# A change to a kernel

A Trainium2 kernel in Tile for eight cores. Each change is traced through the code before it is run; then its result is given, and at the end why.

## The inputs

From the reference program:

~~~python
D_MODEL = 1024
BATCH = 1
SEQ = 512
DEPTH = 2
CTX_LEN = 256
GRID_W = 64
N_BRANCH = 3
BRANCH_W = D_MODEL // 2
RET_HEADS = 4
RET_DK = BRANCH_W // RET_HEADS
DIFF_HEADS = 4
DIFF_DV = BRANCH_W // DIFF_HEADS
DIFF_DQK = DIFF_DV // 2
MLP_GROUPS = 4
MLP_GW = BRANCH_W // MLP_GROUPS
CHUNK = 128
RET_CHUNK = 128
Q_BLOCK = 128
ROPE_BASE = 10000.0
EPS = 1e-6
KV_SIZES = (BRANCH_W, BRANCH_W, BRANCH_W, BRANCH_W)
REST_SIZES = (BRANCH_W,) * 7 + (N_BRANCH * D_MODEL,)
IN_SIZES = KV_SIZES + REST_SIZES
KV_COLS = 4 * BRANCH_W
IN_COLS = KV_COLS + 7 * BRANCH_W + N_BRANCH * D_MODEL
kernel_name = "hybrid_retention_gmlp_diffattn_prefix_dit"
_drawn_inputs = setup_float32
def setup_float32(seed: int = 0) -> dict:
    key = jax.random.key(0)
    ks = jax.random.split(key, 16)
    f32 = jnp.float32
    nrm = jax.random.normal
    x = nrm(ks[0], (BATCH, SEQ, D_MODEL), f32)
    c = nrm(ks[1], (BATCH, D_MODEL), f32)
    ctx = nrm(ks[2], (BATCH, CTX_LEN, D_MODEL), f32)
    c_ctx = nrm(ks[3], (D_MODEL,), f32)
    w_mod = nrm(ks[4], (DEPTH, D_MODEL, 3 * D_MODEL), f32) * (0.5 * D_MODEL ** -0.5)
    b_mod = 0.02 * nrm(ks[5], (DEPTH, 3 * D_MODEL), f32)
    g_pre = 1.0 + 0.05 * nrm(ks[6], (DEPTH, D_MODEL), f32)
    g_post = 1.0 + 0.05 * nrm(ks[7], (DEPTH, D_MODEL), f32)
    w_in = nrm(ks[8], (DEPTH, D_MODEL, IN_COLS), f32) * (D_MODEL ** -0.5)
    base = jnp.log(2.0 ** (5.0 + jnp.arange(RET_HEADS, dtype=f32)) - 1.0)
    ret_decay_logit = base[None, None, :] + 0.1 * nrm(ks[9], (DEPTH, 2, RET_HEADS), f32)
    mlp_w_s = nrm(ks[10], (DEPTH, MLP_GROUPS, CHUNK, CHUNK), f32) * (CHUNK ** -0.5)
    mlp_b_s = 1.0 + 0.1 * nrm(ks[11], (DEPTH, MLP_GROUPS, CHUNK), f32)
    diff_lambda_q = 0.1 * nrm(ks[12], (DEPTH, 2, DIFF_DQK), f32)
    diff_lambda_k = 0.1 * nrm(ks[13], (DEPTH, 2, DIFF_DQK), f32)
    w_branch_out = nrm(ks[14], (DEPTH, N_BRANCH, BRANCH_W, D_MODEL), f32) * (BRANCH_W ** -0.5)
    w_out = nrm(ks[15], (DEPTH, D_MODEL, D_MODEL), f32) * (D_MODEL ** -0.5)
    return {"x": x, "c": c, "ctx": ctx, "c_ctx": c_ctx, "w_mod": w_mod, "b_mod": b_mod,
            "g_pre": g_pre, "g_post": g_post, "w_in": w_in, "ret_decay_logit": ret_decay_logit,
            "mlp_w_s": mlp_w_s, "mlp_b_s": mlp_b_s, "diff_lambda_q": diff_lambda_q,
            "diff_lambda_k": diff_lambda_k, "w_branch_out": w_branch_out, "w_out": w_out}
def setup_float32(seed=0):
    import zlib
    import numpy as np
    out = dict(_drawn_inputs(seed))
    spreads = {}
    factors = {'g_post': 2.762, 'diff_lambda_q': 2.672, 'diff_lambda_k': 8.0}
    for name, (base, spread) in spreads.items():
        noise = np.random.default_rng([zlib.crc32(name.encode()), seed]).standard_normal(out[name].shape)
        drawn = base * np.exp(spread * noise) if base else spread * noise
        out[name] = __import__('jax').numpy.asarray(drawn.astype(out[name].dtype))
    for name, factor in factors.items():
        out[name] = (out[name] * factor).astype(out[name].dtype)
    return out
def setup_inputs():
    return {k: jnp.asarray(v).astype(jnp.bfloat16) for k, v in setup_float32(0).items()}
~~~

## The kernel

This version passes the check below. Parts that the changes do not touch are left out, as marked.

~~~python
import math
import numpy as np
import ml_dtypes
import concourse.bass as bass
from concourse import mybir
from concourse.kernels.custom_comms.operand import get_peer_info
from concourse.libnrt import ArmIdentity
from concourse.replica_groups import logical_to_physical_core_id
BF = mybir.dt.bfloat16
F32 = mybir.dt.float32
ACT = mybir.ActivationFunctionType
OP = mybir.AluOpType
AX = mybir.AxisListType
# ... lines 14 to 33 left out
    rope = np.zeros((2, 128, 4, 384), np.float32)
    rope[:, :, 0, 256:] = 1.0
    rope[:, :, 2, 256:] = 1.0
    sv = np.zeros((2, 128, 8), np.float32)
# ... lines 38 to 43 left out
        sv[s] = np.array([s, 1 - s, 256 + 128 * s, 512 - 128 * s, 128 + 384 * s, 640 - 384 * s, 0, 0])
# ... lines 45 to 49 left out
    diff = (np.arange(256)[None, :] - i[:, None]).astype(np.float32)
    bf = ml_dtypes.bfloat16
    return rope.reshape(2, 128, -1).astype(bf), sv, mats.astype(bf), diff
def kernel(tc, ins, outs):
    nc = tc.nc
    rope_np, sv_np, mats_np, diff_np = _tables()
    rope_d = nc.inline_tensor(rope_np, name="rope_tab")
    sv_d = nc.inline_tensor(sv_np, name="s_tab")
    mats_d = nc.inline_tensor(mats_np, name="mat_tab")
    diff_d = nc.inline_tensor(diff_np, name="diff_tab")
    V, S, G, T = nc.vector, nc.scalar, nc.gpsimd, nc.tensor
# ... lines 61 to 69 left out
    ):
# ... lines 71 to 80 left out
        with tc.manual_schedule(engines={mybir.EngineType.PE, mybir.EngineType.DVE, mybir.EngineType.Activation, mybir.EngineType.Pool, mybir.EngineType.SP}), tc.collective(replica_groups=GROUPS, shared_outs=shared, sems=13) as cc:
            (sem_mod0, sem_mod1, sem_kv0, sem_kv1, sem_st0, sem_st1,
# ... lines 83 to 90 left out
            def group_send(src_of, dst_of, sem):
                for arm, lg, pa in arms():
                    near, far, fmask = [], [], 0
                    for qd in range(4):
                        p = pa(2 * qd + (lg & 1))
                        info = get_peer_info(arm.pa, p)
                        piece = ([src_of(qd)], [bass.Dst(dst_of(lg >> 1), rid=p.rid, pnc=p.pnc, write_sem=sem.sem)])
# ... lines 98 to 120 left out
            def final_fill():
                for arm, lg, pa in arms():
                    if lg:
                        p = pa(lg)
                        for sem in (sem_f0, sem_f1):
                            for _ in range(4):
                                cc.remote_sem_update(sem, pid=p.pnc, routing_id=p.rid, dma_engine_mask=0xFFFF)
            wm = {}
            def load_wm(l):
                wm[l] = wp.tile([128, 8, 384], BF, name="wm", tag="wm")
# ... lines 131 to 171 stand in the diff
                                      reason="few loads in flight")
                chain.append(ins_)
# ... lines 174 to 181 stand in the diff
                wv[l] = wp.tile([128, 8, 2, 128], BF, name="w_v", tag="w_v", bufs=1)
                load_blk(wv[l][:, :, 0, :], l, "rv")
                load_blk(wv[l][:, :, 1, :], l, "dv")
# ... lines 185 to 190 stand in the diff
                for b in ("mu", "mg"):
                    wqk[l][b] = wp.tile([128, 8, 128], BF, name=f"w_{b}", tag=f"w_{b}", bufs=1)
# ... lines 193 to 198 left out
            def load_out(l):
                wbo[l], wou[l] = [], []
                for b in range(3):
                    t = wp.tile([128, 4, 1024], BF, name=f"w_bo{b}", tag=f"w_bo{b}", bufs=1)
                    for h in range(2):
                        throttled(nc.sync.dma_start(
                            out=t[:, 2 * h:2 * h + 2, :],
                            in_=ins["w_branch_out"][l, b].rearrange("(k p) c -> p k c", p=128)[:, 2 * h:2 * h + 2, :]))
                    wbo[l].append(t)
                t = wp.tile([128, 8, 1024], BF, name="w_out", tag="w_out", bufs=1)
                for h in range(4):
                    throttled(nc.sync.dma_start(
# ... lines 211 to 222 stand in the diff
            V.memset(warm[:], 0.0)
            lns = cp.tile([128, 1], F32, name="lns")
            LNS = math.log(128.0 ** -0.5)
            SCL = 128.0 ** -0.5
# ... lines 227 to 231 left out
            def keep_warm(n):
                pw = pp.tile([128, 256], F32, name="pj", tag="pj")
                for _ in range(n):
                    T.matmul(pw[:], lhsT=warm[:, 0:128], rhs=warm[:], start=True, stop=True)
# ... lines 236 to 240 left out
            V.tensor_tensor(labs[:], lab[:], lgx[:], OP.max)
# ... lines 242 to 254 stand in the diff
            V.tensor_scalar(csb[:], cs[:], 0.5, None, OP.mult)
            psc_ = pp.tile([128, 64], BF, name="pj", tag="pj")
            T.transpose(psc_[:, 0:16], csb[:], ident[0:16, 0:16])
            scT = cp.tile([128, 16], BF, name="scT")
# ... lines 259 to 261 left out
            psg_ = pp.tile([128, 64], BF, name="pj", tag="pj")
            T.transpose(psg_[:, 0:38], grow[0:38, :], ident[0:38, 0:38])
            gT = cp.tile([128, 38], F32, name="gT")
            V.tensor_copy(gT[:], psg_[:, 0:38])
# ... lines 266 to 277 stand in the diff
                mv = modall[l][:].rearrange("p r (j v) -> p (r j) v", v=2)
                g = cp.tile([128, 2, 8], F32, name=f"gsx{l}")
# ... lines 280 to 283 left out
            def post_gain(l, mv):
                gg = cp.tile([128, 2, 8], F32, name=f"ggc{l}")
# ... lines 286 to 311 stand in the diff
                sc = cp.tile([128, 16], F32, name=f"msc{l}")
                def col(i):
                    return sc[:, i:i + 1]
# ... lines 315 to 328 left out
                yield
                for jt in range(2):
                    w1 = tp.tile([128, 256], F32, name="mw", tag="mw")
# ... lines 332 to 348 stand in the diff
            rs0 = cp.tile([128, 4], F32, name="rs0")
            for t in (0, 1, 2):
                jk = ap.tile([128, 1024], F32, name="z", tag="z") if t == 1 else ap.tile([128, 1024], BF, name="junk", tag="xnf")
                if t == 1:
                    V.scalar_tensor_tensor(jk[:], xt[:, t, :], 1.0, xt[:, t, :], OP.mult, OP.mult, accum_out=ss0[:, t:t + 1])
                else:
                    S.activation(jk[:], xt[:, t, :], ACT.Square, accum_out=ss0[:, t:t + 1])
            for t in range(3):
                V.tensor_scalar(rs0[:, t:t + 1], ss0[:, t:t + 1], 1.0 / 1024, EPS, OP.mult, OP.add)
# ... lines 358 to 381 stand in the diff
                dprod = tp.tile([128, 256], F32, name="mw", tag="mw")
                G.tensor_tensor(dprod[:], dlam[:, 0, :], dlam[:, 1, :], OP.mult)
                dsum = cp.tile([128, 4], F32, name="dsum")
                V.tensor_reduce(dsum[:], dprod[:].rearrange("p (a b) -> p a b", b=64), AX.X, OP.add)
                dexp = cp.tile([128, 4], F32, name="dexp")
                S.activation(dexp[:], dsum[:], ACT.Exp)
                for l in range(2):
                    V.scalar_tensor_tensor(lam[:, l:l + 1], dexp[:, 2 * l:2 * l + 1], lam_init[l], dexp[:, 2 * l + 1:2 * l + 2], OP.add, OP.subtract)
                yield
            wsT = cp.tile([128, 2, 128], BF, name="wsT")
            def spatial():
                psw = pp.tile([128, 2, 128], BF, name="pj", tag="pj")
                for l in range(2):
# ... lines 395 to 401 stand in the diff
                    while tasks and len(active) < window:
                        active.append(tasks.pop(0))
                    for g in list(active):
                        try:
# ... lines 406 to 418 stand in the diff
                nt = ntile[l]
                kvo = ap.tile([128, 1536], BF, name=f"kvo{l}", tag="kvo")
                rqT = ap.tile([128, 384], BF, name=f"rqT{l}", tag="rqT")
                dqT = ap.tile([128, 384], BF, name=f"dqT{l}", tag="dqT")
                sg = ap.tile([128, 3, 256], BF, name=f"sg{l}", tag="sg")
                mvb = ap.tile([128, 3, 128], BF, name=f"mvb{l}", tag="mvb")
                st = ap.tile([128, nt, 6], F32, name=f"st{l}")
                osend = ap.tile([128, 4, 3, ntok[l]], BF, name=f"osend{l}", tag="osend")
                gsend = ap.tile([128, 4, 6, ntok[l]], BF, name=f"gsend{l}", tag="gsend")
                def proj(ps_, wk, ctx, k0=0, k1=8):
                    n = 384 if ctx else 256
                    for k in range(k0, k1):
                        T.matmul(ps_[:, 0:n], lhsT=wk(k), rhs=h[:, k, 0:n], start=(k == 0), stop=(k == 7))
# ... lines 432 to 446 stand in the diff
                def values(t):
                    ps_ = pp.tile([128, 256], F32, name="pj", tag="pj")
# ... lines 449 to 471 stand in the diff
                    yield
                def spread(fn, src, dst, br):
                    fn(dst[:, :, br, 0:64], src[:, 0:256].rearrange("p (a b) -> p a b", a=4), 0)
                    if full:
# ... lines 476 to 494 stand in the diff
                    j = kt % 3
                    rsrc[kt] = (buf[:, j * 128:(j + 1) * 128], buf[:, 768 + 256 * j:896 + 256 * j],
                                buf[:, 384 + j * 128:512 + j * 128], buf[:, 896 + 256 * j:1024 + 256 * j])
                ret_c1, ret_c2 = 1.0 / (128 * 0.25), EPS / 0.25
                on = ap.tile([128, 2, 3, 128], BF, name=f"on{l}", tag="on")
                rss = ap.tile([128, 12], F32, name=f"rss{l}", tag="rss")
                A = ap.tile([128, 6, 256], BF, name=f"A{l}", tag="A")
                Ac = ap.tile([128, 2, 128], BF, name="Ac") if full else None
                def ret_own():
# ... lines 504 to 532 stand in the diff
                    V.tensor_scalar(rss[:, 3 + t:4 + t], rss[:, t:t + 1], ret_c1, ret_c2, OP.mult, OP.add)
                    rsqrt(rss[:, 6 + t:7 + t], rss[:, 3 + t:4 + t], 1)
                    yield
                    V.scalar_tensor_tensor(on[:, 0, t, :], ps_[:], rss[:, 6 + t:7 + t], sg[:, t, 0:128], OP.mult, OP.mult)
# ... lines 537 to 539 left out
                def diff(t):
                    nk = 384 if t < 2 else 128
# ... lines 542 to 558 stand in the diff
                    V.tensor_tensor(pm[0][:, :, 0:nk], pm[0][:, :, 0:nk], pm[1][:, :, 0:nk], OP.subtract)
                    V.tensor_scalar(c(6), c(2), c(2), dc2, OP.mult, OP.mult)
                    yield
                    pst = pp.tile([128, 6, 128], BF, name="pj", tag="pj")
                    kts = list(range(6)) if t < 2 else [2, 5]
# ... lines 564 to 575 stand in the diff
                    V.tensor_scalar(c(8), c(7), dc1, c(6), OP.mult, OP.add)
# ... lines 577 to 581 left out
                def mix():
# ... lines 583 to 589 left out
                    yield
                    pss = pp.tile([128, 384], F32, name="pj", tag="pj")
# ... lines 592 to 597 stand in the diff
                    spread(lambda d, s_, i: V.scalar_tensor_tensor(
                        d, s_, 0.5, ug[:, 256 * i:256 * i + (128 if i else 256)].rearrange("p (a b) -> p a b", a=4), OP.mult, OP.mult),
                        spb, osend, 1)
# ... lines 601 to 614 stand in the diff
                        for t in range(nt):
                            T.transpose(pst[:, t * 128:(t + 1) * 128], on[:, i, t, :], ident)
                        if i:
# ... lines 618 to 637 stand in the diff
                n = ntok[l]
                yT = ap.tile([128, 2, 4, n], BF, name=f"yT{l}", tag="yT")
                P = ap.tile([128, 8, 384], BF, name=f"P{l}", tag="hT")[:].rearrange("p k t -> p (k t)")[:, 0:24 * n].rearrange("p (a b t) -> p a b t", a=4, b=6)
# ... lines 641 to 645 left out
                                two = pp.tile([128, 2, 512], F32, name="sc", tag="sc", bufs=2)
                            ps_ = two[:, b % 2, 0:4 * n].rearrange("p (c t) -> p c t", c=4)
                        else:
                            ps_ = pp.tile([128, 4, n], F32, name="pj", tag="pj")[:]
# ... lines 650 to 659 left out
                for hf in (0, 1):
                    pv = P[:, 2 * hf:2 * hf + 2].rearrange("p a b t -> p (a b t)")
                    V.tensor_tensor(pv, pv, grecv[l][:, 2 * hf:2 * hf + 2].rearrange("p a b t -> p (a b t)"), OP.mult)
                    pb = P[:, 2 * hf:2 * hf + 2].rearrange("p a (b h) t -> p a b (h t)", h=2)
# ... lines 664 to 679 stand in the diff
                for h in range(2):
# ... lines 681 to 692 stand in the diff
            for h in merge(0, xres, x1):
                if xn1 is None:
# ... lines 695 to 702 left out
            psh = pp.tile([128, 8, 96], BF, name="pj", tag="pj")
# ... lines 704 to 707 left out
            for v, (a, b) in enumerate(((0, 64), (64, 96))):
                V.tensor_tensor(hm[:, :, a:b], psh[:, :, a:b], gsx[1][:, v, :].unsqueeze(2).to_broadcast([128, 8, b - a]), OP.mult)
# ... lines 710 to 727 stand in the diff
                final_send(h, xf[:, h * 512:(h + 1) * 512], (sem_f0, sem_f1)[h])
# ... lines 729 to 734 left out
~~~

## The check

Each version is built for the chip and then run in the instruction-level simulator with its race detector on. The run must end, and the outputs must be finite and agree with the reference within bounds. A version can fail by a data race, a semaphore race, a deadlock, NaN or inf, wrong values, a read of memory that it has not written, or a refusal by the build. The simulator fills memory that was never written with NaN and refuses most reads of bytes that still belong to an earlier tile. Tile gives a tile its slot at its first write; tiles of one tag take their slots in the order in which the code first writes them, while other ready work may be reordered; a deadlock over slots is found when the kernel is built.

## Change 1, to the kernel above

~~~diff
--- before.py
+++ after.py
@@ -131,41 +131,51 @@
                 for h in range(2):
                     nc.sync.dma_start(out=wm[l][:, 4 * h:4 * h + 4, :],
                                       in_=ins["w_mod"][l].rearrange("(k p) c -> p k c", p=128)[:, 4 * h:4 * h + 4, :])
+            sync = nc.sync.dma_start
+            crow = cp.tile([16, 128], BF, name="crow")
+            sync(out=crow[0:8, :], in_=ins["c"][0].rearrange("(k p) -> k p", p=128))
+            sync(out=crow[8:16, :], in_=ins["c_ctx"].rearrange("(k p) -> k p", p=128))
             load_wm(0)
             rdl = cp.tile([128, 4], BF, name="rdl")
             S.dma_start(out=rdl[:], in_=ins["ret_decay_logit"].rearrange("l t h -> (l t h)").partition_broadcast(128))
-            crow = cp.tile([16, 128], BF, name="crow")
-            S.dma_start(out=crow[0:8, :], in_=ins["c"][0].rearrange("(k p) -> k p", p=128))
-            S.dma_start(out=crow[8:16, :], in_=ins["c_ctx"].rearrange("(k p) -> k p", p=128))
             mats = cp.tile([128, 3, 128], BF, name="mats")
             S.dma_start(out=mats[:], in_=mats_d[:, :, :])
             ident = mats[:, 0, :]
+            grow = cp.tile([64, 128], BF, name="grow")
+            S.dma_start(out=grow[32:38, :], in_=ins["b_mod"].rearrange("l (k p) -> (l k) p", p=128))
+            sync(out=grow[0:16, :], in_=ins["g_pre"].rearrange("l (k p) -> (l k) p", p=128))
+            sync(out=grow[16:32, :], in_=ins["g_post"].rearrange("l (k p) -> (l k) p", p=128))
             xt = ap.tile([128, 3, 1024], BF, name="xt", tag="xt")
-            nc.sync.dma_start(out=xt[:, 0:2, :], in_=ins["x"][0].rearrange("(t p) d -> p t d", p=128))
-            nc.sync.dma_start(out=xt[:, 2, :], in_=ins["ctx"][0])
-            grow = cp.tile([64, 128], BF, name="grow")
-            S.dma_start(out=grow[0:16, :], in_=ins["g_pre"].rearrange("l (k p) -> (l k) p", p=128))
-            S.dma_start(out=grow[16:32, :], in_=ins["g_post"].rearrange("l (k p) -> (l k) p", p=128))
-            S.dma_start(out=grow[32:38, :], in_=ins["b_mod"].rearrange("l (k p) -> (l k) p", p=128))
+            for t in range(2):
+                sync(out=xt[:, t, :], in_=ins["x"][0, 128 * t:128 * t + 128, :])
+            sync(out=xt[:, 2, :], in_=ins["ctx"][0])
+            dif = cp.tile([128, 256], F32, name="dif")
+            sync(out=dif[:], in_=diff_d[:, :])
             sv = cp.tile([128, 8], F32, name="sv")
-            nc.sync.dma_start(out=sv[:], in_=sv_d[bass.ds(s, 1), :, :].rearrange("a p n -> p (a n)"))
-            dif = cp.tile([128, 256], F32, name="dif")
-            S.dma_start(out=dif[:], in_=diff_d[:, :])
+            sync(out=sv[:], in_=sv_d[bass.ds(s, 1), :, :].rearrange("a p n -> p (a n)"))
             rope = cp.tile([128, 4, 384], BF, name="rope")
             dlam = cp.tile([128, 2, 256], BF, name="dlam")
             wsr = cp.tile([128, 2, 128], BF, name="wsr")
             bs = cp.tile([128, 2, 128], BF, name="bs")
             def load_rest():
-                nc.sync.dma_start(out=rope[:], in_=rope_d[bass.ds(s, 1), :, :].rearrange("a p (n t) -> p (a n) t", t=384))
-                S.dma_start(out=dlam[:, 0, :], in_=ins["diff_lambda_q"].rearrange("l t h -> (l t h)").partition_broadcast(128))
-                S.dma_start(out=dlam[:, 1, :], in_=ins["diff_lambda_k"].rearrange("l t h -> (l t h)").partition_broadcast(128))
-                S.dma_start(out=wsr[:], in_=ins["mlp_w_s"].rearrange("l g i j -> i (l g) j"))
-                S.dma_start(out=bs[:], in_=ins["mlp_b_s"].rearrange("l g i -> (l g i)").partition_broadcast(128).rearrange("p (l i) -> p l i", l=2))
+                throttled(sync(out=rope[:], in_=rope_d[bass.ds(s, 1), :, :].rearrange("a p (n t) -> p (a n) t", t=384)))
+            def load_small():
+                sync(out=dlam[:, 0, :], in_=ins["diff_lambda_q"].rearrange("l t h -> (l t h)").partition_broadcast(128))
+                sync(out=dlam[:, 1, :], in_=ins["diff_lambda_k"].rearrange("l t h -> (l t h)").partition_broadcast(128))
+                sync(out=wsr[:], in_=ins["mlp_w_s"].rearrange("l g i j -> i (l g) j"))
+                sync(out=bs[:], in_=ins["mlp_b_s"].rearrange("l g i -> (l g i)").partition_broadcast(128).rearrange("p (l i) -> p l i", l=2))
             BLK = {"rk": 0, "rv": 1, "dk": 2, "dv": 3, "rq": 4, "rg": 5, "dq": 6, "dg": 7, "mu": 8, "mv": 9, "mg": 10}
             wqk = [{} for _ in range(2)]
             wv, wg, wl, wbo, wou = {}, {}, {}, {}, {}
             chain = []
+            def after(ins_, other):
+                tc.add_manual_dep(ins_.ins, other.ins.name,
+                                  mybir.DependencyInfo(mybir.DependencyClass.Sync, mybir.DependencyReason.DATA),
+                                  reason="send first")
+            hold = []
             def throttled(ins_):
+                while hold:
+                    after(ins_, hold.pop())
                 if len(chain) >= 3:
                     tc.add_manual_dep(ins_.ins, chain[-3].ins.name,
                                       mybir.DependencyInfo(mybir.DependencyClass.Sync, mybir.DependencyReason.DATA),
@@ -174,8 +184,10 @@
             def load_blk(dst, l, b):
                 throttled(nc.sync.dma_start(
                     out=dst, in_=ins["w_in"][l].rearrange("(k p) c -> p k c", p=128)[:, :, bass.ds(q * 128 + BLK[b] * 512, 128)]))
-            def load_in(l, then=lambda: None):
+            def load_in(l, then=lambda: None, then2=lambda: None):
                 for b in ("rk", "dk"):
+                    if b == "dk":
+                        yield
                     wqk[l][b] = wp.tile([128, 8, 128], BF, name=f"w_{b}", tag=f"w_{b}", bufs=1)
                     load_blk(wqk[l][b][:], l, b)
                 then()
@@ -185,6 +197,7 @@
                 for b in ("rq", "dq"):
                     wqk[l][b] = wp.tile([128, 8, 128], BF, name=f"w_{b}", tag=f"w_{b}", bufs=1)
                     load_blk(wqk[l][b][:], l, b)
+                then2()
                 wg[l] = wp.tile([128, 8, 3, 128], BF, name="w_g", tag="w_g", bufs=1)
                 for i, b in enumerate(("rg", "dg", "mv")):
                     load_blk(wg[l][:, :, i, :], l, b)
@@ -211,12 +224,9 @@
                         out=t[:, 2 * h:2 * h + 2, :],
                         in_=ins["w_out"][l].rearrange("(k p) c -> p k c", p=128)[:, 2 * h:2 * h + 2, :]))
                 wou[l] = t
-            load_in(0, load_rest)
-            xres = ap.tile([96, 1024], BF, name="xres")
-            nc.sync.dma_start(out=xres[0:64], in_=ins["x"][0, bass.ds(q * 64, 64), :])
-            nc.sync.dma_start(out=xres[64:96], in_=ins["ctx"][0, bass.ds(q * 32, 32), :])
-            load_wm(1)
-            load_out(0)
+            early = load_in(0, load_rest, load_small)
+            next(early)
+            dm = cp.tile([128, 4], F32, name="dm")
             mhalf = cp.tile([128, 4], F32, name="mhalf")
             V.memset(mhalf[:], -0.5)
             warm = cp.tile([128, 256], BF, name="warm")
@@ -242,13 +252,13 @@
             lm = cp.tile([128, 4], F32, name="lm")
             V.tensor_scalar(lm[:], lab[:], 0.0, None, OP.max)
             le = cp.tile([128, 4], F32, name="le")
+            S.activation(dm[:], mhalf[:], ACT.Exp)
             S.activation(le[:], labs[:], ACT.Exp, scale=-1.0)
             ct = cp.tile([16, 128], F32, name="ct")
             S.activation(ct[:], crow[:], ACT.Tanh, scale=0.5)
             ll = cp.tile([128, 4], F32, name="ll")
             S.activation(ll[:], le[:], ACT.Ln, bias=1.0)
-            dexp0 = cp.tile([128, 4], F32, name="dexp0")
-            S.activation(dexp0[:], le[:], ACT.Exp)
+            S.activation(dm[:], le[:], ACT.Exp)
             cs = cp.tile([16, 128], F32, name="cs")
             V.scalar_tensor_tensor(cs[:], ct[:], 1.0, crow[:], OP.add, OP.mult)
             csb = cp.tile([16, 128], BF, name="csb")
@@ -266,12 +276,18 @@
             gsx, ggp = {}, {}
             def modulation(l, sem):
                 ml = cp.tile([128, 6], F32, name=f"modloc{l}")
-                psm = [pp.tile([128, 2], F32, name="pj", tag="pj") for j in range(3)]
-                for k in range(8):
-                    for j in range(3):
-                        T.matmul(psm[j][:], lhsT=wm[l][:, k, j * 128:(j + 1) * 128], rhs=scT[:, k::8], start=(k == 0), stop=(k == 7))
+                if l:
+                    psl = pp.tile([128, 6], F32, name="pj", tag="pj")
+                    psm = [psl[:, 2 * j:2 * j + 2] for j in range(3)]
+                else:
+                    psm = [pp.tile([128, 2], F32, name="pj", tag="pj")[:] for j in range(3)]
+                order = [(k, j) for k in range(8) for j in range(3)] if l == 0 else [(k, j) for j in range(3) for k in range(8)]
+                for k, j in order:
+                        T.matmul(psm[j], lhsT=wm[l][:, k, j * 128:(j + 1) * 128], rhs=scT[:, k::8], start=(k == 0), stop=(k == 7))
                 for j in range(3):
-                    V.tensor_scalar(ml[:, 2 * j:2 * j + 2], psm[j][:], gT[:, 32 + 3 * l + j:33 + 3 * l + j], None, OP.add)
+                    last = V.tensor_scalar(ml[:, 2 * j:2 * j + 2], psm[j], gT[:, 32 + 3 * l + j:33 + 3 * l + j], None, OP.add)
+                if l == 0:
+                    hold.append(last)
                 inc = cc.remote_dma_broadcast_einops(modall[l][:], ml[:], remote_sem=sem, repeat="R p f -> S p R f")
                 cc.wait_inc(sem, inc, acquire=[modall[l][:]])
             def gains(l):
@@ -286,26 +302,36 @@
                 for v in range(2):
                     V.tensor_tensor(gg[:, v, :], mv[:, 16:24, v], gT[:, 16 + l * 8:24 + l * 8], OP.mult)
                 ge = tp.tile([128, 8, 96], BF, name="gexp", tag="gexp", bufs=1)
-                G.tensor_copy(ge[:, :, 0:64], gg[:, 0, :].unsqueeze(2).to_broadcast([128, 8, 64]))
-                G.tensor_copy(ge[:, :, 64:96], gg[:, 1, :].unsqueeze(2).to_broadcast([128, 8, 32]))
+                V.tensor_copy(ge[:, :, 0:64], gg[:, 0, :].unsqueeze(2).to_broadcast([128, 8, 64]))
+                V.tensor_copy(ge[:, :, 64:96], gg[:, 1, :].unsqueeze(2).to_broadcast([128, 8, 32]))
+                yield
                 r = ap.tile([96, 1024], BF, name=f"ggp{l}")
+                ggp[l] = r
                 for h in range(2):
                     psr = pp.tile([96, 512], F32, name="pj", tag="pj")
                     for k4 in range(4):
                         T.matmul(psr[:, k4 * 128:(k4 + 1) * 128], lhsT=ge[:, h * 4 + k4, :], rhs=ident, start=True, stop=True)
+                    yield
                     S.copy(r[:, h * 512:(h + 1) * 512], psr[:])
-                ggp[l] = r
-            keep_warm(4)
+            keep_warm(18)
             modulation(0, sem_mod0)
+            for _ in early:
+                pass
+            xres = ap.tile([96, 1024], BF, name="xres")
+            load_wm(1)
+            load_out(0)
+            sync(out=xres[0:64], in_=ins["x"][0, bass.ds(q * 64, 64), :])
+            sync(out=xres[64:96], in_=ins["ctx"][0, bass.ds(q * 32, 32), :])
             idsc = cp.tile([128, 128], BF, name="idsc")
-            G.tensor_scalar(idsc[:], ident, SCL, None, OP.mult)
             rpos = cp.tile([128, 2, 256], F32, name="rpos")
             rneg = cp.tile([128, 2, 256], F32, name="rneg")
-            for jt in range(2):
-                G.tensor_scalar(rpos[:, jt, :], dif[:], -128.0 * jt, 0.0, OP.add, OP.max)
-                G.tensor_tensor(rneg[:, jt, :], rpos[:, jt, :], dif[:], OP.subtract)
-                if jt:
-                    G.tensor_scalar(rneg[:, jt, :], rneg[:, jt, :], 128.0, None, OP.add)
+            def distances():
+                V.tensor_scalar(idsc[:], ident, SCL, None, OP.mult)
+                for jt in range(2):
+                    V.tensor_scalar(rpos[:, jt, :], dif[:], -128.0 * jt, 0.0, OP.add, OP.max)
+                for jt in range(2):
+                    V.tensor_tensor(rneg[:, jt, :], rpos[:, jt, :], dif[:], OP.subtract)
+                V.tensor_scalar(rneg[:, 1, :], rneg[:, 1, :], 128.0, None, OP.add)
             Mx, Mc = {}, {}
             def masks(l):
                 f, b = lg[:, 2 * l:2 * l + 1], lg[:, 2 * l + 1:2 * l + 2]
@@ -332,17 +358,19 @@
                     V.tensor_scalar(w1[:], rneg[:, jt, :], b, None, OP.mult)
                     V.scalar_tensor_tensor(w1[:], rpos[:, jt, :], f, w1[:], OP.mult, OP.add)
                     S.activation(M[:, jt, :], w1[:], ACT.Exp, bias=lns[:])
-                    G.tensor_tensor(M[:, jt, jt * 128:(jt + 1) * 128], M[:, jt, jt * 128:(jt + 1) * 128], idsc[:], OP.add)
+                    yield
+                    V.tensor_tensor(M[:, jt, jt * 128:(jt + 1) * 128], M[:, jt, jt * 128:(jt + 1) * 128], idsc[:], OP.add)
                     yield
                 for kt, o in ((2, 8), (5, 10)):
                     e2 = tp.tile([128, 256], BF, name="mw2", tag="mw2")
                     S.activation(M[:, kt, :], dif[:], ACT.Exp, scale=f, bias=col(o))
                     S.activation(e2[:], dif[:], ACT.Exp, scale=col(4), bias=col(o + 1))
-                    G.tensor_tensor(M[:, kt, :], M[:, kt, :], e2[:], OP.add)
+                    yield
+                    V.tensor_tensor(M[:, kt, :], M[:, kt, :], e2[:], OP.add)
                     yield
                 if l == 0:
                     mc = ap.tile([128, 2, 128], BF, name="Mc")
-                    G.tensor_copy(mc[:, 0, :], M[:, 0, 0:128])
+                    V.tensor_copy(mc[:, 0, :], M[:, 0, 0:128])
                     S.activation(mc[:, 1, :], dif[:, 0:128], ACT.Exp, scale=col(2), bias=col(6))
                     Mc[0] = mc
             ss0 = cp.tile([128, 4], F32, name="ss0")
@@ -358,24 +386,22 @@
                 rsqrt(rs0[:, t:t + 1], rs0[:, t:t + 1], 1)
             for t in range(3):
                 V.tensor_scalar(xt[:, t, :], xt[:, t, :], rs0[:, t:t + 1], None, OP.mult)
+            distances()
             mk0 = masks(0)
             next(mk0)
             keep_warm(16)
             hT = ap.tile([128, 8, 384], BF, name="hT", tag="hT")
-            psx = []
-            for k2 in range(4):
-                pst = pp.tile([128, 2, 384], BF, name="pj", tag="pj")
-                for i in range(2):
-                    for t in range(3):
-                        T.transpose(pst[:, i, t * 128:(t + 1) * 128], xt[:, t, (2 * k2 + i) * 128:(2 * k2 + i + 1) * 128], ident)
-                psx.append(pst)
-            pw = pp.tile([128, 2, 512], F32, name="sc", tag="sc", bufs=2)
-            for _ in range(12):
-                T.matmul(pw[:, 0, 0:256], lhsT=warm[:, 0:128], rhs=warm[:], start=True, stop=True)
+            psx = [pp.tile([128, 4, 256], BF, name="pj", tag="pj") for _ in range(2)]
+            psc_ = pp.tile([128, 8, 128], BF, name="pj", tag="pj")
+            for k in range(8):
+                for t in range(3):
+                    T.transpose(psx[k // 4][:, k % 4, t * 128:(t + 1) * 128] if t < 2 else psc_[:, k, :],
+                                xt[:, t, k * 128:(k + 1) * 128], ident)
+            keep_warm(6)
             mv0 = gains(0)
             for k in range(8):
-                V.tensor_scalar(hT[:, k, 0:256], psx[k // 2][:, k % 2, 0:256], gsx[0][:, 0, k:k + 1], mv0[:, k, 0:1], OP.mult, OP.add)
-                S.activation(hT[:, k, 256:384], psx[k // 2][:, k % 2, 256:384], ACT.Identity, scale=gsx[0][:, 1, k:k + 1], bias=mv0[:, k, 1:2])
+                V.tensor_scalar(hT[:, k, 0:256], psx[k // 4][:, k % 4, :], gsx[0][:, 0, k:k + 1], mv0[:, k, 0:1], OP.mult, OP.add)
+                S.activation(hT[:, k, 256:384], psc_[:, k, :], ACT.Identity, scale=gsx[0][:, 1, k:k + 1], bias=mv0[:, k, 1:2])
             lam_init = [0.8 - 0.6 * math.exp(-0.3 * l) for l in range(2)]
             lam = cp.tile([128, 2], F32, name="lam")
             def lambdas():
@@ -395,7 +421,7 @@
                     T.transpose(psw[:, l, :], wsr[:, l, :], ident)
                 yield
                 V.tensor_copy(wsT[:], psw[:])
-            def run(tasks, window=2, fill=None):
+            def pipe(tasks, window=2, fill=None):
                 tasks = list(tasks)
                 active = []
                 while tasks or active:
@@ -406,13 +432,12 @@
                             next(g)
                         except StopIteration:
                             active.remove(g)
-                    if fill:
-                        for f in fill:
-                            try:
-                                next(f)
-                                break
-                            except StopIteration:
-                                pass
+                    if fill is not None:
+                        next(fill, None)
+                    yield
+            def run(tasks, window=2, fill=None):
+                for _ in pipe(tasks, window, fill):
+                    pass
             def layer(l, h, side):
                 full = l == 0
                 nq = 384 if full else 256
@@ -432,15 +457,17 @@
                 def roped(blk, dst, n, which, scale):
                     ps_ = pp.tile([128, 384], F32, name="pj", tag="pj")
                     proj(ps_, lambda k: wqk[l][blk][:, k, :], n == 384)
+                    yield
                     zc = tp.tile([128, 256], BF, name="zc", tag="zc")
                     S.activation(zc[:], ps_[:, 0:256], ACT.Copy, scale=scale)
                     t1 = tp.tile([128, 256], BF, name="t1", tag="t1")
-                    G.tensor_tensor(t1[:], zc[:], rope[:, 2 * which, 0:256], OP.mult)
+                    V.tensor_tensor(t1[:], zc[:], rope[:, 2 * which, 0:256], OP.mult)
                     if n == 384:
                         S.activation(dst[:, 256:384], ps_[:, 256:384], ACT.Copy, scale=scale)
                     yield
                     p2 = pp.tile([128, 256], F32, name="pj", tag="pj")
                     T.matmul(p2[:], lhsT=mats[:, 1 + which, :], rhs=zc[:], start=True, stop=True)
+                    yield
                     t2 = tp.tile([128, 256], BF, name="t2", tag="t2")
                     V.tensor_tensor(t2[:], p2[:], rope[:, 2 * which + 1, 0:256], OP.mult)
                     V.tensor_tensor(dst[:, 0:256], t1[:], t2[:], OP.add)
@@ -449,23 +476,23 @@
                     for k in range(8):
                         T.matmul(ps_[:], lhsT=h[:, k, t * 128:(t + 1) * 128], rhs=wv[l][:, k, :, :].rearrange("p a b -> p (a b)"),
                                  start=(k == 0), stop=(k == 7))
-                    V.tensor_copy(kvo[:, 768 + 256 * t:1024 + 256 * t], ps_[:])
-                    yield
+                    yield
+                    S.copy(kvo[:, 768 + 256 * t:1024 + 256 * t], ps_[:])
                 def send_kv():
                     pair_send(kvo[:], peer[l][:], (sem_kv0, sem_kv1)[l])
                     cc.wait_inc((sem_kv0, sem_kv1)[l], 16, acquire=[peer[l][:]])
-                    yield
                 def gate(t):
                     ps_ = pp.tile([128, 384], F32, name="pj", tag="pj")
                     for k in range(8):
                         T.matmul(ps_[:], lhsT=h[:, k, t * 128:(t + 1) * 128], rhs=wg[l][:, k, :, :].rearrange("p a b -> p (a b)"),
                                  start=(k == 0), stop=(k == 7))
+                    yield
                     th = tp.tile([128, 256], F32, name="th", tag="th", bufs=1)
                     S.activation(th[:], ps_[:, 0:256], ACT.Tanh, scale=0.5)
+                    S.copy(mvb[:, t, :], ps_[:, 256:384])
+                    yield
                     V.bn_stats(st[:, t, :], ps_[:, 256:384])
-                    S.copy(mvb[:, t, :], ps_[:, 256:384])
                     V.scalar_tensor_tensor(sg[:, t, :], th[:], 1.0, ps_[:, 0:256], OP.add, OP.mult)
-                    yield
                 def send_stats():
                     group_send(lambda qd: st[:], lambda qs: strecv[l][:, qs], (sem_st0, sem_st1)[l])
                     cc.wait_inc((sem_st0, sem_st1)[l], 32, acquire=[strecv[l][:]])
@@ -476,19 +503,22 @@
                         fn(dst[:, :, br, 64:96], src[:, 256:384].rearrange("p (a b) -> p a b", a=4), 1)
                 ug = ap.tile([128, 384], BF, name=f"ug{l}", tag="ug")
                 ub = ap.tile([128, 384], BF, name=f"ub{l}", tag="ub")
+                made = []
                 def mlp_u():
                     psu = pp.tile([128, 384], F32, name="pj", tag="pj")
                     proj(psu, lambda k: wqk[l]["mu"][:, k, :], full)
+                    yield
                     S.copy(ub[:, 0:nq], psu[:, 0:nq])
-                    yield
                 def mlp_g():
                     psg = pp.tile([128, 384], F32, name="pj", tag="pj")
                     proj(psg, lambda k: wqk[l]["mg"][:, k, :], full)
+                    yield
                     th = tp.tile([128, 384], F32, name="th4", tag="th4")
                     S.activation(th[:, 0:nq], psg[:, 0:nq], ACT.Tanh, scale=0.5)
+                    yield
                     V.scalar_tensor_tensor(ug[:, 0:nq], th[:, 0:nq], 1.0, psg[:, 0:nq], OP.add, OP.mult)
                     G.tensor_tensor(ug[:, 0:nq], ug[:, 0:nq], ub[:, 0:nq], OP.mult)
-                    yield
+                    made.append(1)
                 rsrc = {}
                 for kt in range(6):
                     buf = kvo if kt < 3 else peer[l]
@@ -504,29 +534,31 @@
                     for kt in (0, 1, 2):
                         ps_ = pp.tile([128, 256], F32, name="pj", tag="pj")
                         T.matmul(ps_[:], lhsT=rsrc[kt][0], rhs=rqT[:, 0:256], start=True, stop=True)
+                        yield
                         V.tensor_tensor(A[:, kt, :], ps_[:], Mx[l][:, kt, :], OP.mult)
-                        yield
                 def ret_peer():
                     ps_ = pp.tile([128, 2, 256], F32, name="pj", tag="pj")
                     for i, kt in enumerate((3, 4)):
                         T.matmul(ps_[:, i, :], lhsT=rsrc[kt][0], rhs=rqT[:, 0:256], start=True, stop=True)
+                    yield
                     V.tensor_tensor(A[:, 3:5, :], ps_[:], Mx[l][:, 3:5, :], OP.mult)
-                    yield
                     ps_ = pp.tile([128, 256], F32, name="pj", tag="pj")
                     T.matmul(ps_[:], lhsT=rsrc[5][0], rhs=rqT[:, 0:256], start=True, stop=True)
+                    yield
                     V.tensor_tensor(A[:, 5, :], ps_[:], Mx[l][:, 5, :], OP.mult)
                     if full:
                         ps_ = pp.tile([128, 2, 128], F32, name="pj", tag="pj")
                         for i, kt in enumerate((2, 5)):
                             T.matmul(ps_[:, i, :], lhsT=rsrc[kt][0], rhs=rqT[:, 256:384], start=True, stop=True)
+                        yield
                         V.tensor_tensor(Ac[:], ps_[:], Mc[0][:], OP.mult)
-                    yield
                 def ret_out(t):
                     ps_ = pp.tile([128, 128], F32, name="pj", tag="pj")
                     kts = range(6) if t < 2 else (2, 5)
                     for n, kt in enumerate(kts):
                         lh = A[:, kt, t * 128:(t + 1) * 128] if t < 2 else Ac[:, n, :]
                         T.matmul(ps_[:], lhsT=lh, rhs=rsrc[kt][1], start=(n == 0), stop=(n == len(kts) - 1))
+                    yield
                     jk = tp.tile([128, 128], BF, name="jk", tag="jk")
                     S.activation(jk[:], ps_[:], ACT.Square, accum_out=rss[:, t:t + 1])
                     yield
@@ -542,17 +574,20 @@
                     ko = 384 - nk
                     def c(i):
                         return dss[:, t, i:i + 1]
-                    pm = []
+                    pm, pcs = [], []
                     for m in range(2):
                         psc = pp.tile([128, 2, 512], F32, name="sc", tag="sc", bufs=2)
                         for hb, buf in enumerate((kvo, peer[l])):
                             T.matmul(psc[:, hb, 0:nk], lhsT=dqT[64 * m:64 * m + 64, t * 128:(t + 1) * 128],
                                      rhs=buf[64 * m:64 * m + 64, 384 + ko:768], start=True, stop=True)
-                        V.tensor_reduce(c(m), psc[:, :, 0:nk], AX.XY, OP.max, negate=True)
+                        pcs.append(psc)
+                    yield
+                    for m in range(2):
+                        V.tensor_reduce(c(m), pcs[m][:, :, 0:nk], AX.XY, OP.max, negate=True)
                         p = tp.tile([128, 2, 384], BF, name=f"p{m}", tag=f"p{m}")
-                        S.activation(p[:, :, 0:nk], psc[:, :, 0:nk], ACT.Exp, bias=c(m), accum_out=c(2 + m))
+                        S.activation(p[:, :, 0:nk], pcs[m][:, :, 0:nk], ACT.Exp, bias=c(m), accum_out=c(2 + m))
                         pm.append(p)
-                        yield
+                    yield
                     V.reciprocal(c(4), c(3))
                     V.tensor_scalar(c(5), c(2), lam[:, l:l + 1], c(4), OP.mult, OP.mult)
                     V.tensor_scalar(pm[1][:, :, 0:nk], pm[1][:, :, 0:nk], c(5), None, OP.mult)
@@ -564,12 +599,14 @@
                     for n, kt in enumerate(kts):
                         off = (kt % 3) * 128 if t < 2 else 0
                         T.transpose(pst[:, n, :], pm[0][:, kt // 3, off:off + 128], ident)
+                    yield
                     aT = tp.tile([128, 6, 128], BF, name="aT", tag="aT")
                     S.copy(aT[:, 0:len(kts), :], pst[:, 0:len(kts), :])
                     yield
                     ps_ = pp.tile([128, 128], F32, name="pj", tag="pj")
                     for n, kt in enumerate(kts):
                         T.matmul(ps_[:], lhsT=aT[:, n, :], rhs=rsrc[kt][3], start=(n == 0), stop=(n == len(kts) - 1))
+                    yield
                     jk = tp.tile([128, 128], BF, name="jk", tag="jk")
                     S.activation(jk[:], ps_[:], ACT.Square, accum_out=c(7))
                     yield
@@ -592,6 +629,8 @@
                     for t in range(nt):
                         T.matmul(pss[:, t * 128:(t + 1) * 128], lhsT=vn[:, t, :], rhs=wsT[:, l, :], start=True, stop=True)
                     yield
+                    while not made:
+                        next(fill)
                     spb = tp.tile([128, 384], BF, name="spb", tag="spb", bufs=1)
                     V.tensor_tensor(spb[:, 0:nq].rearrange("p (t i) -> p t i", i=128), pss[:, 0:nq].rearrange("p (t i) -> p t i", i=128),
                                     bs[:, l, :].unsqueeze(1).to_broadcast([128, nt, 128]), OP.add)
@@ -601,14 +640,14 @@
                 def mlog(i):
                     ps_ = pp.tile([128, 384], F32, name="pj", tag="pj")
                     b, hh = i // 2, i % 2
-                    for k0 in (0, 4):
-                        proj(ps_, lambda k: wl[l, b][:, k, hh * 128:(hh + 1) * 128], full, k0, k0 + 4)
-                        if k0:
-                            th = tp.tile([128, 384], F32, name="th4", tag="th4")
-                            S.activation(th[:, 0:nq], ps_[:, 0:nq], ACT.Tanh, scale=0.5)
-                            eng = V if i == 5 else G
-                            spread(lambda d, s_, _: eng.tensor_scalar(d, s_, 1.0, None, OP.add), th, gsend, i)
-                        yield
+                    proj(ps_, lambda k: wl[l, b][:, k, hh * 128:(hh + 1) * 128], full, 0, 4)
+                    yield
+                    proj(ps_, lambda k: wl[l, b][:, k, hh * 128:(hh + 1) * 128], full, 4, 8)
+                    yield
+                    th = tp.tile([128, 384], F32, name="th4", tag="th4")
+                    S.activation(th[:, 0:nq], ps_[:, 0:nq], ACT.Tanh, scale=0.5)
+                    yield
+                    spread(lambda d, s_, _: V.tensor_scalar(d, s_, 1.0, None, OP.add), th, gsend, i)
                 def outs_t():
                     for br, i in ((0, 0), (2, 1)):
                         pst = pp.tile([128, 384], BF, name="pj", tag="pj")
@@ -618,20 +657,29 @@
                             spread(lambda d, s_, _: S.copy(d, s_), pst, osend, br)
                         else:
                             spread(lambda d, s_, _: V.tensor_copy(d, s_), pst, osend, br)
-                        yield
                     group_send(lambda qd: osend[:, qd], lambda qs: orecv[l][:, qs], (sem_o0, sem_o1)[l])
                     cc.wait_inc((sem_o0, sem_o1)[l], 32, acquire=[orecv[l][:]])
                 run([roped("rk", kvo[:, 0:384], 384, 0, 1.0), roped("dk", kvo[:, 384:768], 384, 1, 1.0),
-                     values(0), values(1), values(2)], fill=side[0])
-                run([send_kv()])
-                run([roped("rq", rqT, nq, 0, 1.0), roped("dq", dqT, nq, 1, 0.125)]
-                    + [gate(t) for t in range(nt)] + [send_stats()], fill=side[1])
-                run([mlp_u(), ret_own(), mlp_g()])
+                     values(0), values(1), values(2)], 3, fill=side[0])
+                send_kv()
+                for _ in side[0]:
+                    pass
+                run([roped("rq", rqT, nq, 0, 1.0), roped("dq", dqT, nq, 1, 0.125), gate(0), ret_own(), gate(1)], 3, fill=side[1])
+                for _ in side[1] or ():
+                    pass
                 ml = [mlog(i) for i in range(6)]
-                dts = [diff(0), ret_peer(), diff(1), ret_out(0), mix()] + ([diff(2)] if full else []) + [ret_out(t) for t in range(1, nt)]
-                run(dts, 3, fill=ml[0:3])
-                run([outs_t()])
-                run(ml)
+                def last_gate():
+                    if full:
+                        yield from gate(2)
+                    yield from send_stats()
+                bts = [last_gate(), mlp_u(), mlp_g()] + side[2] + ml[:3]
+                fill = pipe(bts, 2)
+                dts = [diff(0), ret_peer(), ret_out(0), diff(1), mix()] + ([diff(2)] if full else []) + [ret_out(t) for t in range(1, nt)]
+                run(dts, 2, fill=fill)
+                tail = pipe([fill] + ml[3:], 2)
+                next(tail)
+                outs_t()
+                run([tail])
                 group_send(lambda qd: gsend[:, qd], lambda qs: grecv[l][:, qs], (sem_g0, sem_g1)[l])
                 cc.wait_inc((sem_g0, sem_g1)[l], 32, acquire=[grecv[l][:]])
             def merge(l, res, dst):
@@ -664,16 +712,16 @@
                     V.tensor_tensor(pb[:, :, 0, :], pb[:, :, 0, :], pb[:, :, 1, :], OP.add)
                     V.tensor_tensor(yT[:, hf].rearrange("p (a b) t -> p a (b t)", a=2), pb[:, :, 0, :], pb[:, :, 2, :], OP.add)
                 keep_warm(8)
-                pso = pp.tile([128, 2, 512], F32, name="sc", tag="sc", bufs=2)
                 sm = ap.tile([128, 8], F32, name=f"sm{l}")
                 z = ap.tile([128, 1024], F32, name="z", tag="z")
                 jk = ap.tile([128, 1024], BF, name="junk", tag="xnf")
                 for h in range(2):
+                    pso = pp.tile([128, 512], F32, name="pj", tag="pj")
                     for k in range(8):
-                        T.matmul(pso[0:n, h, :], lhsT=yT[:, k // 4, k % 4, :], rhs=wou[l][:, k, h * 512:(h + 1) * 512],
+                        T.matmul(pso[0:n, :], lhsT=yT[:, k // 4, k % 4, :], rhs=wou[l][:, k, h * 512:(h + 1) * 512],
                                  start=(k == 0), stop=(k == 7))
-                    S.activation(jk[0:n, h * 512:(h + 1) * 512], pso[0:n, h, :], ACT.Square, accum_out=sm[0:n, h:h + 1])
-                    V.tensor_tensor(z[0:n, h * 512:(h + 1) * 512], pso[0:n, h, :], ggp[l][0:n, h * 512:(h + 1) * 512], OP.mult)
+                    S.activation(jk[0:n, h * 512:(h + 1) * 512], pso[0:n, :], ACT.Square, accum_out=sm[0:n, h:h + 1])
+                    V.tensor_tensor(z[0:n, h * 512:(h + 1) * 512], pso[0:n, :], ggp[l][0:n, h * 512:(h + 1) * 512], OP.mult)
                 V.tensor_tensor(sm[0:n, 2:3], sm[0:n, 0:1], sm[0:n, 1:2], OP.add)
                 V.tensor_scalar(sm[0:n, 3:4], sm[0:n, 2:3], 1.0 / 1024, 4 * EPS, OP.mult, OP.add)
                 rsqrt(sm[0:n, 4:5], sm[0:n, 3:4], 1)
@@ -681,12 +729,12 @@
                     cols = slice(h * 512, (h + 1) * 512)
                     V.scalar_tensor_tensor(dst[0:n, cols], z[0:n, cols], sm[0:n, 4:5], res[0:n, cols], OP.mult, OP.add)
                     yield h
-            for _ in mk0:
+            def mod1():
+                modulation(1, sem_mod1)
+                yield
+            layer(0, hT, (pipe([mk0], 1), pipe([spatial(), lambdas()], 1), [mod1(), post_gain(0, mv0)]))
+            for _ in load_in(1):
                 pass
-            layer(0, hT, ([lambdas()], [spatial()]))
-            modulation(1, sem_mod1)
-            post_gain(0, mv0)
-            load_in(1)
             x1 = ap.tile([96, 1024], F32, name="x1")
             sn = ap.tile([128, 8], F32, name="sn")
             xn1 = None
@@ -710,18 +758,19 @@
                 V.tensor_tensor(hs[:, :, a:b], hm[:, :, a:b], mv1[:, 0:8, v].unsqueeze(2).to_broadcast([128, 8, b - a]), OP.add)
             group_send(lambda qd: hs[:], lambda qs: hall[:, qs], sem_h)
             cc.wait_inc(sem_h, 32, acquire=[hall[:]])
-            final_fill()
-            for _ in masks(1):
-                pass
-            post_gain(1, mv1)
-            keep_warm(20)
+            mk1 = masks(1)
+            next(mk1)
+            keep_warm(24)
+            def fills():
+                final_fill()
+                yield
             hT1 = ap.tile([128, 8, 384], BF, name="hT1", tag="xt")
             for k2 in range(4):
                 V.tensor_copy(hT1[:, 2 * k2:2 * k2 + 2, 0:256].rearrange("p k (q t) -> p k q t", t=64),
                               hall[:, :, 2 * k2:2 * k2 + 2, 0:64].rearrange("p q k t -> p k q t"))
                 S.copy(hT1[:, 2 * k2:2 * k2 + 2, 256:384].rearrange("p k (q t) -> p k q t", t=32),
                        hall[:, :, 2 * k2:2 * k2 + 2, 64:96].rearrange("p q k t -> p k q t"))
-            layer(1, hT1, ([], []))
+            layer(1, hT1, (pipe([mk1], 1), None, [fills(), post_gain(1, mv1)]))
             load_out(1)
             xf = ap.tile([64, 1024], BF, name="xf", tag="xf")
             for h in merge(1, x1, xf):
~~~

### Trace

1. Hunks in order.
 - Loads: `crow`, `grow`, `xt`, `dif`, `sv` and the small tables move to the SP queue. `after`/`hold` are added to `throttled`. `load_in` becomes a generator.
 - `dm` replaces `dexp0`.
 - `modulation`: layer 1 packs three groups into `psl`, tag "pj".
 - `post_gain` and `masks` gain yields and move from G to V.
 - `keep_warm` counts change, and `distances()` is new.
 - The hT build takes two `psx` tiles and one `psc_`, tag "pj".
 - `run` is rebuilt on `pipe`.
 - Every task of `layer` yields between its PE work and its readers.
 - `made`, `last_gate` and `tail` are new. `send_kv` and `outs_t` become plain calls.
 - `merge` moves `pso` from "sc" to "pj".
 - `modulation(1)`, `post_gain` and `final_fill` become filler tasks.

2. Loads. Does each name get written before its first read? `next(early)` loads `w_rk` and stops at `if b == "dk": yield`. `for _ in early: pass` runs after `modulation(0, sem_mod0)`, so `dk`, `rope`, `wv`, `rq`, `dq`, the small tables and `wg` are all issued before `layer(0, ...)`. `rope`, `dlam`, `wsr` and `bs` have readers only in the layer or its side tasks. `grow[0:38]` is filled by rows 0:16, 16:32 and 32:38, and its transpose reads `grow[0:38, :]`. `dm` is written from `mhalf` after that tile's memset, then from `le`; no printed line reads it. Closed.

3. Can `hold` make a cycle? The first `throttled` call after modulation(0) waits on its last `V.tensor_scalar`. That instruction needs `wm[0]`, `scT` and `gT`. Their loads (`load_wm(0)`, `crow`, `mats`, `grow`) precede the held DMA in program order. The only earlier throttled DMA is `w_rk`, which does not wait on it. No cycle.

4. PSUM groups. Layer 1 has three column pairs in one bank, and the Trainium skill's PSUM page says a first matmul clears the written bits of its whole bank. Does one start break an open group? The order for l=1 is j outer, k inner: j=0 runs k=0..7, then j=1 starts. Each group is complete before the next start, and only bits are cleared, not data. For l=0 the groups interleave, but `psm` is three tiles in separate banks. `psx` and `psc_` hold transposes only, with no accumulation. [128,4,256] BF is 2048 bytes, and so is [128,8,128]. Each is exactly one bank.

5. "pj" slots. "sc" has two tiles of 4 KiB, which is 4 of 8 banks, so "pj" can have at most four; the old four live `psx` tiles agree with four. Under `manual_schedule` a fifth live tile whose readers come later would block. The counts:
 - hT build: 2 `psx` + 1 `psc_` + the `keep_warm(6)` tile = 4. The warm tile has no reader.
 - First run: window 3, one tile per task; masks use none. 3.
 - Second run: window 3 plus `spatial`'s `psw`. 4 at most.
 - `dts` window 2 plus `fill` window 2, each task holding at most one: `roped`, `ret_peer`, `diff` and `post_gain` read the previous tile before allocating the next. 4.
 - `outs_t`: allocates and reads at once, beside what `tail` has left open.
 - `merge`: `pso` per half is read at once.
 Closed at four.

6. How far is `fill` when `tail` begins? In layer 0: rounds 1-4 last_gate; 1-2 mlp_u; 3-5 mlp_g; 5-6 mod1; 6-9 post_gain; 7-10 ml0; 10-13 ml1; 11-14 ml2. `dts` with three diffs of at least eight calls, two at a time, takes over 20 rounds. So `fill` is exhausted; `next(tail)` drops it and opens ml3, giving `outs_t` one neighbour. Layer 1 needs about 13 filler rounds against at least 15. Shared "th4": at round 13 ml1's spread is issued before ml2's tanh, so the order holds even with one slot.

7. "th" has bufs=1. gate(0) writes it in round 2 and reads it in round 3. gate(1) starts after that, and gate(2) is in `fill`. One live at a time. Closed.

8. `ret_own` runs beside `roped("rq")`: is `rqT` read before it is written? roped: proj, zc, p2, then dst in call 4. gate(0) ends in call 3. `ret_own` joins in round 4, after rq and dq in the list; in that round rq writes `rqT` first, then `ret_own`'s matmul is issued. Program order gives a true dependence. `Mx[l]`: `for _ in side[0]: pass` exhausts the masks first.

9. "sc" with both `psc` tiles open in one `diff`. diff(0) fills both in call 1 and reads both in call 2. diff(1) starts once ret_out(0) leaves, about round 9, and diff(2) after mix. Each fill finds the former pair already read. The two m values use different row tiles, but the tiles never share a bank, which the skill's PSUM page asks for. Closed.

10. `mix`: `while not made: next(fill)`. Could `fill` be running, or exhausted with `made` empty? `mix` is called from the `dts` pipe, while `fill` is suspended, so no re-entry. `made.append(1)` falls in filler round 5, and mix joins near round 10. `ug` is written before it is read. `strecv` is waited for in `send_stats`, filler round 3 at the latest.

11. Plain calls. `send_kv` and `outs_t` have lost every yield, so calling them executes them. `send_stats` keeps the yield, so `yield from` works. `side[1] or ()` handles None in layer 1.

12. Semaphores. `modulation(1)` keeps `sem_mod1` with its single wait. `final_fill` still precedes `final_send` in program order, since `run([tail])` exhausts the fillers. Waits sit in the same order on all cores. `gsx[1]`/`mv1` follow `mod1`; `ggp` is written before `merge`.

13. Operand legality. G→V moves are SBUF operands on VectorE. PSUM readers are V or S with one PSUM input each. `idsc`, `rpos` and `rneg` are written by `distances()` before `masks(0)`.

14. The riskiest access is `ret_own` reading `rqT`, closed by `dst[:, 0:256]` being issued first in round 4; next comes the slot count of four. The pool sizes are not printed. No fault was found, so the forecast is a pass.

Verdict before the run: it passes the check (chance of passing: 79 in 100).

### Result

The version passed the check.

## Why change 1 passed

A near version deadlocked:

~~~text
concourse.bass_interp.DeadlockException: Deadlock detected!
Tile pj_919 (needed by I-922, InstMatmult from kernel.py::282) is waiting for a slot of tag 'pj' (without tag= or offset=, a tile's tag is its name) of pool 'ps' (bufs=4); all of that tag's slots are held by pj_743, pj_909, pj_917, pj_918.
Tile w_mu_1483 (needed by I-1484, InstDMACopy from kernel.py::185) is waiting for a slot of tag 'w_mu' (without tag= or offset=, a tile's tag is its name) of pool 'wpool' (bufs=1); all of that tag's slots are held by w_mu_266.
If the tiles on a line above must be live at the same time, raise bufs= for their tag or give some of them another tag.
[cut]
~~~

From that version to this one:

~~~diff
--- before.py
+++ after.py
@@ -277,10 +277,14 @@
             def modulation(l, sem):
                 ml = cp.tile([128, 6], F32, name=f"modloc{l}")
-                psm = [pp.tile([128, 2], F32, name="pj", tag="pj") for j in range(3)]
-                for k in range(8):
-                    for j in range(3):
-                        T.matmul(psm[j][:], lhsT=wm[l][:, k, j * 128:(j + 1) * 128], rhs=scT[:, k::8], start=(k == 0), stop=(k == 7))
+                if l:
+                    psl = pp.tile([128, 6], F32, name="pj", tag="pj")
+                    psm = [psl[:, 2 * j:2 * j + 2] for j in range(3)]
+                else:
+                    psm = [pp.tile([128, 2], F32, name="pj", tag="pj")[:] for j in range(3)]
+                order = [(k, j) for k in range(8) for j in range(3)] if l == 0 else [(k, j) for j in range(3) for k in range(8)]
+                for k, j in order:
+                        T.matmul(psm[j], lhsT=wm[l][:, k, j * 128:(j + 1) * 128], rhs=scT[:, k::8], start=(k == 0), stop=(k == 7))
                 for j in range(3):
-                    last = V.tensor_scalar(ml[:, 2 * j:2 * j + 2], psm[j][:], gT[:, 32 + 3 * l + j:33 + 3 * l + j], None, OP.add)
+                    last = V.tensor_scalar(ml[:, 2 * j:2 * j + 2], psm[j], gT[:, 32 + 3 * l + j:33 + 3 * l + j], None, OP.add)
                 if l == 0:
                     hold.append(last)
@@ -500,4 +504,5 @@
                 ug = ap.tile([128, 384], BF, name=f"ug{l}", tag="ug")
                 ub = ap.tile([128, 384], BF, name=f"ub{l}", tag="ub")
+                made = []
                 def mlp_u():
                     psu = pp.tile([128, 384], F32, name="pj", tag="pj")
@@ -514,4 +519,5 @@
                     V.scalar_tensor_tensor(ug[:, 0:nq], th[:, 0:nq], 1.0, psg[:, 0:nq], OP.add, OP.mult)
                     G.tensor_tensor(ug[:, 0:nq], ug[:, 0:nq], ub[:, 0:nq], OP.mult)
+                    made.append(1)
                 rsrc = {}
                 for kt in range(6):
@@ -624,4 +630,6 @@
                         T.matmul(pss[:, t * 128:(t + 1) * 128], lhsT=vn[:, t, :], rhs=wsT[:, l, :], start=True, stop=True)
                     yield
+                    while not made:
+                        next(fill)
                     spb = tp.tile([128, 384], BF, name="spb", tag="spb", bufs=1)
                     V.tensor_tensor(spb[:, 0:nq].rearrange("p (t i) -> p t i", i=128), pss[:, 0:nq].rearrange("p (t i) -> p t i", i=128),
@@ -658,9 +666,15 @@
                     pass
                 run([roped("rq", rqT, nq, 0, 1.0), roped("dq", dqT, nq, 1, 0.125), gate(0), ret_own(), gate(1)], 3, fill=side[1])
+                for _ in side[1] or ():
+                    pass
                 ml = [mlog(i) for i in range(6)]
-                bts = ([gate(2)] if full else []) + [send_stats()] + side[2] + [mlp_u(), mlp_g()] + ml[:3]
+                def last_gate():
+                    if full:
+                        yield from gate(2)
+                    yield from send_stats()
+                bts = [last_gate(), mlp_u(), mlp_g()] + side[2] + ml[:3]
                 fill = pipe(bts, 2)
                 dts = [diff(0), ret_peer(), ret_out(0), diff(1), mix()] + ([diff(2)] if full else []) + [ret_out(t) for t in range(1, nt)]
-                run(dts, 3, fill=fill)
+                run(dts, 2, fill=fill)
                 tail = pipe([fill] + ml[3:], 2)
                 next(tail)
~~~

The place most easily broken is the tag `pj`, whose four slots the message prints as `bufs=4`. Every task that uses `pj`, except `mod1`, now yields between its matmuls and the instruction that reads their tile, so an open task holds a slot while other tasks issue work.

What keeps the count at four is `run(dts, 2, fill=fill)` beside `fill = pipe(bts, 2)`, together with the packed `psl`: layer 1's modulation takes one `pj` tile where the near version took three. Neither change is run without the other.

The near version had `run(dts, 3, fill=fill)` and three tiles `psm` inside a filler task. Its build stopped with `pj_919` waiting while `pj_743`, `pj_909`, `pj_917` and `pj_918` held all four slots. The message places the matmul that needs `pj_919` at line 282, which by the diff's line numbers is the `T.matmul` of `modulation`; `pj_917` and `pj_918`, numbered just before it, fit the other two tiles of that `psm`. The remaining two holders likely belong to suspended tasks; the message does not name their tasks. The `w_mu_1483` line is likely a consequence, since `w_mu_266` is released only after `mlp_u` has run.

The near version also let `mix` read `ug` with nothing forcing `mlp_g` to have been issued; `while not made:` followed by `next(fill)` now forces it. What that line alone prevents is not run.

On a chip. No chip run of this version is shown, and a pass in the simulator leaves that open.

The trace in hindsight. The forecast was right. Step 5 decided it, with the slot count of four for windows of two and two; the pass confirms that it fits. Step 5 inferred four slots from the four banks that `sc` leaves and from the old four live `psx` tiles, as the pool's line is left out; the message's `bufs=4` confirms it. Its list leaves out l=0's three `psm`, which are allocated before the layer, and its words "each task holding at most one" hold for `mod1` only through the packed `psl`. Steps 6 to 10 rest on hand-counted rounds, and the `mix` body before its first printed yield is left out. Step 10's order for `ug` does not need its counts, because `while not made:` enforces it. Step 1 is wrong on the loads: `xt` and `sv` were on the SP queue already, and rows 32:38 of `grow` stay on the `S` queue. Step 5 names `roped` among the tasks of `dts` and `fill`, where it does not run; its count does not change. No step checks `A`: a window of three would open `ret_out(0)` beside `ret_peer` and issue its reads of `A[:, 3]` to `A[:, 5]` before `ret_peer` writes them, and the window of two starts it only after `ret_peer` has ended.

To carry over. When tasks that share PSUM slots gain a yield between a tile's matmuls and its reader, add up the tiles every open task can hold, filler tasks included, against the tag's `bufs`; and check that a filler's product is forced to be issued before the task that reads it.
